# A change to a kernel

A Trainium2 kernel in raw Bass. Each change is traced through the code before it is run; then its result is given, and at the end why.

## The inputs

From the reference program:

~~~python
D_MODEL = 1024
BATCH = 1
SEQ = 512
DEPTH = 1
PLE_DIM = 256
HEAD_DIM = 64
A_Q_HEADS = 8
A_KV_HEADS = 2
A_GROUP = A_Q_HEADS // A_KV_HEADS
A_WINDOW = 128
B_HEADS = 8
B_PATTERNS = ((128, 1), (512, 4), (2048, 16))
N_HEADS_TOTAL = A_Q_HEADS + B_HEADS
A_Q = A_Q_HEADS * HEAD_DIM
A_KV = A_KV_HEADS * HEAD_DIM
B_W = B_HEADS * HEAD_DIM
D_IN = A_Q + 2 * A_KV + 3 * B_W
D_MIX = A_Q + B_W
D_FF = 2816
NUM_BUCKETS = 32
MAX_DISTANCE = 2048
BLOCK = 128
EPS = 1e-6
NEG_INF = -1e30
DEPTH_2 = 2
CTX_LEN = 256
GRID_W = 64
FOURIER_WIDTH = D_MODEL // 4
N_FOURIER_HEADS = 4
FOURIER_HEAD_DIM = FOURIER_WIDTH // N_FOURIER_HEADS
V_HEAD_DIM = 64
QK_NOPE_DIM = 64
QK_ROPE_DIM = 32
QK_HEAD_DIM = QK_NOPE_DIM + QK_ROPE_DIM
N_MLA_HEADS = (D_MODEL - FOURIER_WIDTH) // V_HEAD_DIM
MLA_WIDTH = N_MLA_HEADS * V_HEAD_DIM
Q_LORA_RANK = 384
KV_LORA_RANK = 128
MIX_WIDTH = FOURIER_WIDTH + MLA_WIDTH
IN_PROJ_WIDTH = FOURIER_WIDTH + Q_LORA_RANK + KV_LORA_RANK + QK_ROPE_DIM
def setup_inputs(seed=0):
    out = dict(first_inputs(seed))
    for name, value in second_inputs(seed + 1).items():
        if name != "x":
            out[name + "_2"] = value
    return out
def setup_inputs(seed=0):
    import zlib
    import numpy as np
    out = dict(_drawn_inputs(seed))
    spreads = {}
    factors = {'sinks': 8.0,
     'ffn2_pre_g': 2.878,
     'ffn2_post_g': 4.119,
     'ple_pre_g': 5.462,
     'ctx_2': 7.904,
     'c_ctx_2': 2.847,
     'b_ada_2': 3.662,
     'g_mix_2': 8.0,
     'b_fourier_2': 8.0,
     'g_q_a_2': 8.0,
     'w_q_b_2': 3.04,
     'g_kv_a_2': 8.0,
     'g_ffn_2': 8.0,
     'b_dw_2': 8.0,
     'g_final_2': 2.829}
    for name, (base, spread) in spreads.items():
        noise = np.random.default_rng([zlib.crc32(name.encode()), seed]).standard_normal(out[name].shape)
        drawn = base * np.exp(spread * noise) if base else spread * noise
        out[name] = __import__('jax').numpy.asarray(drawn.astype(out[name].dtype))
    for name, factor in factors.items():
        out[name] = (out[name] * factor).astype(out[name].dtype)
    return out
~~~

## The kernel

This version passes the check below. Parts that the changes do not touch are left out, as marked.

~~~python
from contextlib import ExitStack
import math
import numpy as np
import concourse.bass as bass
from concourse import mybir
F32 = mybir.dt.float32
F32R = mybir.dt.float32r
ALU = mybir.AluOpType
ACT = mybir.ActivationFunctionType
AX_X = mybir.AxisListType.X
P = 128
D = 1024
KD = D // P
TL, TC = 512, 256
DFF = 2816
KF = DFF // P
SLAB = 8 * P
RAW = 2
HL = 4
BODY = 4
HD = 64
N_BUCKETS = 32
NTAB = 640
NEG = -1e30
EPS = 1e-6
MLA_H, NOPE, ROPE = 12, 64, 32
MLA_SCALE = (NOPE + ROPE) ** -0.5
NMOD = 48
def bucket_tables():
# ... lines 30 to 32 left out
    half = N_BUCKETS // 2
# ... lines 34 to 65 left out
class Cols:
    def __init__(self):
        self.at, self.n = {}, 0
    def add(self, name, tiles):
        self.at[name] = self.n
        self.n += tiles
# ... lines 72 to 80 left out
class Role:
    def __init__(self, sem, primed=0):
        self.sem, self.n, self.primed = sem, primed, primed
    def span(self, units):
        s = Span(self.sem, self.n)
        self.n += units
        return s
class Span:
    def __init__(self, sem, base):
        self.sem, self.base = sem, base
# ... lines 91 to 100 stand in the diff
        fn(k % body, k // body)
def build(nc, d):
    ctx = ExitStack()
    with ctx:
# ... lines 105 to 107 left out
        def sb(name, shape, dt=F32, at=None):
            size = int(np.prod(shape[1:])) * 4
            if at is None:
                at = place["next"]
                place["next"] += (size + 31) // 32 * 32
                assert place["next"] <= top, name
            return nc.alloc_sbuf_tensor_at(name, shape, dt, offset=at)
        KB = 1024
# ... lines 116 to 134 left out
        XN = place["next"]
        xnh = sb("xnh", [P, KD, TL], F32R)
        xnl = sb("xnl", [P, KD, TL], F32R)
        HM = place["next"]
        hmh = sb("hmh", [P, KF, TL], F32R)
        hml = sb("hml", [P, KF, TL], F32R)
        SH = place["next"]
        sil = sb("sil", [P, TL])
# ... lines 143 to 153 stand in the diff
        f_hm = sb("f_hm", [P, KD, TL], at=HM + 72 * KB)
        nt2 = {k: sb("nt2_" + k, s, at=HM + o * KB) for k, s, o in
               (("sq", [P, 1, TL], 68), ("rstd", [P, TL], 70), ("tmp", [P, 1, TL], 86))}
        silu_c = sb("silu_c", [P, 2, D], at=CX)
# ... lines 158 to 161 left out
        tab = sb("tab", [P, 4, NTAB // 2], at=HM + 108 * KB)
# ... lines 163 to 171 left out
        sg = sb("sg", [P, KD, TL], at=HM)
        p_raw = sb("p_raw", [P, 2, TL], at=HM + 36 * KB)
        ph = sb("ph", [P, 2, TL], F32R, at=HM + 40 * KB)
        pl = sb("pl", [P, 2, TL], F32R, at=HM + 44 * KB)
# ... lines 176 to 194 left out
        yout = sb("yout", [P, KD, TL], at=XN)
        ps = ctx.enter_context(nc.psum_tensor("ps", [P, 8, TL], F32))
# ... lines 197 to 211 left out
        for name, primed in (
# ... lines 213 to 215 left out
                ("x", 0), ("xp", 0), ("cx", 4), ("fsb", 0), ("sq", 0), ("acc", 0), ("ss", 0), ("std", 0), ("rstd", 0),
                ("tmp", 0), ("xn_hi", 0), ("xn", 0), ("upd", 0), ("ev_a", 4), ("ev_d", 4),
                ("qst", 0), ("S", 0), ("mx", 0), ("negm", 0), ("exp", 0), ("rinv", 0),
                ("PT", 0), ("cp_a", 0), ("cp_d", 0), ("pv", 0), ("o", 0),
# ... lines 220 to 226 stand in the diff
            count[kind] += n
            return b
        def col(name, n=0):
            return cols[:, bass.ds(COLS.at[name] + n, 1)]
        hi_done, lo_done, used = r["slab_hi"].span(0), r["slab_lo"].span(0), r["slab_used"].span(0)
        def load(e, s0, i):
            e.wait_ge(*lo_done.on(s0 + BODY * i - RAW))
            e.dma_start(raw[:, s0 % RAW, :], d["ws"][bass.ds(s0 + BODY * i, 1)].rearrange("a p n -> (a p) n")) \
                .then_inc(raw_full[s0 % RAW], 16)
        def split_hi(e, s0, i=0):
            if isinstance(i, int) and s0 + BODY * i >= count["slabs"]:
                return
            e.wait_ge(raw_full[s0 % RAW], 16 * (s0 // RAW + 1) + 16 * (BODY // RAW) * i)
            e.wait_ge(*used.on(s0 + BODY * i - HL))
            e.activation(whi[:, s0 % HL, :], raw[:, s0 % RAW, :], ACT.Copy).then_inc(hi_done.sem, 1)
        def split_lo(e, s0, i=0):
            if isinstance(i, int) and s0 + BODY * i >= count["slabs"]:
                return
            e.wait_ge(*hi_done.on(s0 + BODY * i))
            e.tensor_tensor(wlo[:, s0 % HL, :], raw[:, s0 % RAW, :], whi[:, s0 % HL, :].bitcast(F32),
                            ALU.subtract).then_inc(lo_done.sem, 1)
        def slab(s0):
            return whi[:, s0 % HL, :], wlo[:, s0 % HL, :]
        def ring_act(e, base, n, evac=lambda j, i: None):
            def step(j, i):
                e.wait_ge(*used.on(base + BODY * i + j))
                evac(j, i)
                split_hi(e, base + j + HL, i)
            units(e, n, BODY, step)
        def ring_dve(e, base, n, evac=lambda j, i: None):
            def step(j, i):
                e.wait_ge(*used.on(base + BODY * i + j))
                evac(j, i)
                split_lo(e, base + j + HL, i)
            units(e, n, BODY, step)
        def ring_pe(e, base, n, mms):
            def step(j, i):
                e.wait_ge(*lo_done.on(base + BODY * i + j))
                mms(j, i, *slab(base + j)).then_inc(used.sem, 1)
            units(e, n, BODY, step)
        def mm3(e, out, a, b, start, stop):
            e.matmul(out, a[0], b[0], start=start, stop=False, skip_group_check=True)
            e.matmul(out, a[0], b[1], start=False, stop=False, skip_group_check=True)
            return e.matmul(out, a[1], b[0], start=False, stop=stop, skip_group_check=True)
        def blk(pair, b, n=P):
            return tuple(w[:, b * n:(b + 1) * n] for w in pair)
        def dense(e, out, w, acts, T, kb=KD, wait_k=None):
            for k in range(kb):
                if wait_k is not None:
                    wait_k(k)
# ... lines 277 to 282 stand in the diff
            LOADS = 6
            def __init__(self):
                self.const = r["const"].span(4)
                self.negs = r["negs"].span(1)
                self.silu = r["silu_c"].span(1)
                self.first = None
                self.mm, self.relx = r["tab_mm"].span(1), r["relx"].span(1)
                self.tsb = r["tab_sb"].span(1)
            def wait(self, e):
                e.wait_ge(s_setup, 16 * self.LOADS)
            def pool(self, e):
# ... lines 294 to 301 left out
                self.wait(e)
                e.tensor_copy(relx[:].rearrange("b (h r) -> b h r", r=16),
                              rel[:].unsqueeze(2).broadcast_to([N_BUCKETS + 1, 16, 16])).then_inc(self.relx.sem, 1)
            def act(self, e):
                for c in range(2):
                    load_x(e, c)
                for dst, src in ((cols[:], d["cols"]), (onehot[:], d["onehot"]), (rel[0:N_BUCKETS, :], d["rel_bias"]),
                                 (ident[:], d["ident"]), (negs[:, 0:8], d["sinks"].partition_broadcast(P)),
                                 (negs[:, 8:16], d["no_sinks"].partition_broadcast(P))):
# ... lines 311 to 327 stand in the diff
                m, a, b = ((0, 0, 3), (0, 3, 6), (0, 6, 8), (1, 0, 3), (1, 3, 6), (1, 6, 8))[part]
                src = tab[:, 2 * m:2 * m + 2, :].rearrange("p c x -> p (c x)").unsqueeze(1)
                dst = d["tables"][m].rearrange("h (r i) x -> (h r) i x", r=16)
                e.dma_start(dst[:, a:b, :], src.broadcast_to([P, b - a, NTAB])).then_inc(s_tab, 16)
            def pe(self, e):
                e.wait_ge(*self.const.on(3))
            def pe_rest(self, e):
                self.wait(e)
                e.wait_ge(*self.relx.on(0))
                for m in range(2):
                    for c in range(2):
                        mm = e.matmul(ps[:, 2 * m + c, 0:320], relx[:, P * m:P * m + P],
                                      onehot[:, m, c * 320:(c + 1) * 320], start=True, stop=True)
# ... lines 341 to 355 stand in the diff
                self.sq, self.ss = r["sq"].span(n), r["ss"].span(n)
                self.std, self.rs = r["std"].span(1), r["rstd"].span(1)
                if outs is not None:
                    self.tmp, self.hi, self.out = r["tmp"].span(n), r["xn_hi"].span(n), r["xn"].span(n)
                if plain is not None:
                    self.out = r["yout"].span(n)
            def act_squares(self, e, first=0, last=None):
                for n in range(first, self.n if last is None else last):
                    self.ready(e, n)
                    if n >= 4:
                        e.wait_ge(*self.ss.on(n - 4))
                    e.activation(self.t["sq"][:, n % 4, 0:self.T], self.srcs[n], ACT.Square).then_inc(self.sq.sem, 1)
            def pe_stats(self, e, first=0, last=None):
                for n in range(first, self.n if last is None else last):
                    e.wait_ge(*self.sq.on(n))
                    e.matmul(ps[:, self.bank, 0:self.T], ones[:], self.t["sq"][:, n % 4, 0:self.T], start=n == 0,
                             stop=n == self.n - 1, skip_group_check=True).then_inc(self.ss.sem, 1)
            def act_std(self, e, half=False):
                e.wait_ge(*self.ss.on(self.n - 1))
                f = 4.0 if half else 1.0
                e.activation(self.t["rstd"][:, 0:self.T], ps[:, self.bank, 0:self.T], ACT.Sqrt,
                             scale=f / self.dim, bias=eps[:, int(half):int(half) + 1]).then_inc(self.std.sem, 1)
# ... lines 378 to 383 stand in the diff
                    e.activation(self.outs[0][:, n, 0:self.T], self.t["tmp"][:, n % 2, 0:self.T], ACT.Identity,
                                 bias=self.shift(n)).then_inc(self.hi.sem, 1)
            def dve_tiles(self, e):
                e.wait_ge(*self.rs.on(0))
                def lo(n):
                    e.wait_ge(*self.hi.on(n))
                    e.scalar_tensor_tensor(out=self.outs[1][:, n, 0:self.T], in0=self.t["tmp"][:, n % 2, 0:self.T],
                                           scalar=self.shift(n), in1=self.outs[0][:, n, 0:self.T].bitcast(F32),
                                           op0=ALU.add, op1=ALU.subtract).then_inc(self.out.sem, 1)
# ... lines 393 to 395 left out
                    e.scalar_tensor_tensor(out=self.t["tmp"][:, n % 2, 0:self.T], in0=self.srcs[n],
                                           scalar=self.gain(n), in1=self.t["rstd"][:, 0:self.T],
                                           op0=ALU.mult, op1=ALU.mult).then_inc(self.tmp.sem, 1)
# ... lines 399 to 407 left out
        class Modulation:
            def __init__(self, l):
                self.l, self.first = l, take("ada", NMOD)
                self.prod, self.prod_d = r["prod"].span(NMOD), r["prod_d"].span(NMOD)
                self.acc = r["mod_acc"].span(2 * NMOD)
                self.mod, self.gain = r["mod"].span(1), r["gain"].span(4)
# ... lines 414 to 428 left out
            def finish(self, e):
                e.wait_ge(*self.acc.on(2 * NMOD - 1))
                l, c = self.l, COLS.at[f"b_ada{self.l}"]
                e.tensor_tensor(mod[:, l], mod[:, l], cols[:, c:c + NMOD].unsqueeze(2).broadcast_to([P, NMOD, 2]),
                                ALU.add).then_inc(self.mod.sem, 1)
                e.wait_ge(*self.mod.on(0))
                for st in range(2):
                    for w, (g0, g) in enumerate(((8, "g_mix"), (32, "g_ffn"))):
                        c = COLS.at[f"{g}{l}"]
                        e.scalar_tensor_tensor(out=gains[:, l, st, w, :], in0=mod[:, l, g0:g0 + KD, st], scalar=1.0,
                                               in1=cols[:, c:c + KD], op0=ALU.add, op1=ALU.mult) \
                            .then_inc(self.gain.sem, 1)
        class Tiles:
            def __init__(self, units_):
                self.units = units_
            def on(self, n):
# ... lines 445 to 524 stand in the diff
                if conv is not None:
                    self.yg, self.yv = r["yg"].span(KF), r["yv"].span(KF)
                    self.cg, self.cv = r["cg"].span(2 * KF), r["cv"].span(2 * KF)
            def pe(self, e):
                T, acts = self.T, (xnh, xnl)
# ... lines 530 to 538 stand in the diff
                def hid(m, q):
                    e.wait_ge(*self.h.on(m))
                    e.activation(hmh[:, bass.ds(m, 1), 0:T].rearrange("p a t -> p (a t)"), hbuf[:, q, 0:T],
                                 ACT.Copy).then_inc(self.h_hi.sem, 1)
                def evac(j, i):
                    q, m = j // 2, 2 * i + j // 2
# ... lines 545 to 551 stand in the diff
                        return
                    l = self.conv
                    y, ro, off = (yg, self.yg, 0) if j % 2 == 0 else (yv, self.yv, KF)
# ... lines 555 to 557 left out
                    if j % 2 == 1:
                        e.wait_ge(*self.cg.on(2 * m + 1))
                        e.wait_ge(*self.h.on(m - 1))
                        e.activation(sil[:, 0:T], yg[:, q, 0:T], ACT.Silu, bias=col(f"b_dw{l}", m)) \
                            .then_inc(self.sil.sem, 1)
                        split_hi(e, self.base + j + HL, i)
                        hid(m, q)
                def step(j, i):
                    e.wait_ge(*used.on(self.base + BODY * i + j))
# ... lines 567 to 569 left out
                    if self.mods is not None:
                        self.mods.act(e, BODY * i + j, j % 2)
                units(e, 2 * KF, BODY, step)
            def pool(self, e):
                if self.mods is not None:
# ... lines 575 to 587 stand in the diff
                    dst = (slice(None), bass.ds(m, 1), slice(0, T))
                    e.tensor_tensor(hml[dst].rearrange("p a t -> p (a t)"), hbuf[:, q, 0:T],
                                    hmh[dst].rearrange("p a t -> p (a t)").bitcast(F32),
                                    ALU.subtract).then_inc(self.h_lo.sem, 1)
                def conv(j, m, q):
# ... lines 593 to 595 left out
                    for k, (o, s, w) in enumerate(((slice(1, T), slice(0, T - 1), f"w_dw0{l}"),
# ... lines 597 to 599 left out
                        e.scalar_tensor_tensor(out=y[:, q, o], in0=ps[:, j, s], scalar=col(w, m + off), in1=y[:, q, o],
                                               op0=ALU.mult, op1=ALU.add).then_inc(dn.sem, 1)
                def step(j, i):
                    q, m = j // 2, 2 * i + j // 2
                    e.wait_ge(*used.on(self.base + BODY * i + j))
                    if self.conv is not None:
# ... lines 606 to 612 stand in the diff
                        else:
                            e.wait_ge(*self.cv.on(2 * m + 1))
                            make_h(m, q, yv[:, q, 0:T])
# ... lines 616 to 624 stand in the diff
            SH = KF // 2
            def __init__(self, T, gu, stream=None, gate=None, x_role=None):
                self.T, self.gu, self.gate = T, gu, gate
# ... lines 628 to 641 left out
            def bank(self, n):
# ... lines 643 to 687 left out
            def update(self, e, hf):
                xs, T = self.stream
# ... lines 690 to 692 left out
            def dve(self, e):
                def step(hf, b, j, i, k):
# ... lines 695 to 703 left out
                    if self.guest is not None and hf == 1 and isinstance(k, int) and k == 2:
                        self.guest.dve_rstd(e)
                        self.guest.dve_tiles(e)
                self.halves(e, step)
# ... lines 708 to 716 stand in the diff
                        e.wait_ge(*down.fsb.on(n))
# ... lines 718 to 724 stand in the diff
                self.down.pe(e)
                self.post.pe(e)
# ... lines 727 to 739 left out
        class Attention:
            def __init__(self, heads, tt, tiles, q, k, v, qst, p, pt, mix, dk, scale, ready, q0=0, kslot=None,
# ... lines 742 to 878 left out
            def __init__(self, mix, n, tt, outs, ready):
                self.mix, self.n, self.tt = mix, n, tt
                self.outs, self.ready = outs, ready
                self.mm, self.hi, self.out = r["mt_mm"].span(n), r["mt_hi"].span(n), r["mt"].span(n)
# ... lines 883 to 901 left out
        class Mixer1:
            EARLY, N, H, STEPS = 5, len(IN1), 16, 18
            BANKS = ((7,), (5,), (2,), (7,), (5,), (2,), (5,), (7,), (2, 5), (2, 5), (7, 5), (7, 5), (7,), (5,), (7,), (7,),
# ... lines 905 to 1161 left out
            def combine(self, e, h):
# ... lines 1163 to 1165 left out
                for u, qt, bank_done in self.order(h):
                    first, n = self.keys(h, qt)
                    at, g0 = self.p_at(h, qt), (3 - qt + first) * P
                    e.wait_ge(*self.S.on(bank_done))
                    e.tensor_tensor_reduce(out=sp[h % 2][:, at:at + n], in0=self.s_ap(h, qt), in1=strip[h % 2][:, g0:g0 + n],
                                           scale=-0.125, scalar=negs[:, h:h + 1], op0=ALU.add, op1=ALU.min,
# ... lines 1172 to 1226 left out
        class OutProj:
            guest = None
            def __init__(self, T, acts, ready, stream=None, gate=None, x_role=None):
                self.T, self.acts, self.ready, self.stream, self.gate = T, acts, ready, stream, gate
                self.base = take("slabs", KD)
                self.out = r["ev_a"].span(KD) if gate is None else r[x_role].span(KD)
            def pe(self, e):
                self.ready(e)
                def mms(j, i, hi, lo):
                    k = BODY * i + j
                    e.wait_ge(*self.out.on(k - 4))
                    return dense(e, ps[:, j, 0:self.T], (hi, lo), self.acts, self.T)
# ... lines 1239 to 1243 left out
            def act(self, e):
# ... lines 1245 to 1251 left out
                def evac(j, i):
                    n = BODY * i + j
                    e.activation(f_hm[:, bass.ds(n, 1), :].rearrange("p a t -> p (a t)"), ps[:, j, :],
                                 ACT.Identity, bias=col("b_out", n)).then_inc(self.out.sem, 1)
                ring_act(e, self.base, KD, evac)
            def dve(self, e):
                if self.gate is None:
                    return ring_dve(e, self.base, KD)
                xs, T = self.stream
                def evac(j, i):
                    n = BODY * i + j
                    xa = xs[:, bass.ds(n, 1), 0:T].rearrange("p a t -> p (a t)")
                    e.scalar_tensor_tensor(out=xa, in0=ps[:, j, 0:T], scalar=self.gate(n), in1=xa, op0=ALU.mult,
                                           op1=ALU.add).then_inc(self.out.sem, 1)
                ring_dve(e, self.base, KD, evac)
# ... lines 1267 to 1289 stand in the diff
                            mm = mm3(e, ps[:, n, :], blk(slab(self.base + KD + s), 2 * n + k), (ph[:, k, :], pl[:, k, :]),
                                     k == 0, k == 1)
                        mm.then_inc(self.e.sem if n < 3 else used.sem, 1)
            def act(self, e):
                e.wait_ge(*self.mods.gain.on(3))
# ... lines 1295 to 1320 stand in the diff
        class LatentIn:
            def __init__(self, T, xn, key0, rotate, full):
                self.T, self.tt, self.xn, self.key0, self.rotate, self.full = T, T // P, xn, key0, rotate, full
# ... lines 1324 to 1329 left out
            def cq_ready(self, e, c):
                e.wait_ge(*self.cq.on(c if self.full else 0))
            def pe(self, e):
                T, acts = self.T, (xnh, xnl)
# ... lines 1334 to 1389 left out
        class Fourier:
            def __init__(self, l, T, inp, nq, nkv):
# ... lines 1392 to 1474 left out
            def __init__(self, norm):
                self.norm = norm
# ... lines 1477 to 1486 left out
            def __init__(self, T, norm, rotate, four):
                self.T, self.norm, self.rotate, self.four = T, norm, rotate, four
                self.base = take("slabs", MLA_H // 2)
                self.a = r["ev_a"].span(MLA_H)
                self.v = r["q_add"].span(MLA_H if rotate else 0)
                self.rot = r["rot"].span(2 * MLA_H if rotate else 0)
# ... lines 1493 to 1531 left out
            def __init__(self, T, norm, key0, after=None):
                self.T, self.tt, self.norm, self.key0, self.after = T, T // P, norm, key0, after
                self.base = take("slabs", 2)
                n = MLA_H // 2 + self.tt
                self.vt = r["vt"].span(self.tt)
                self.a, self.v = r["ev_a"].span(n), r["ev_d"].span(n)
# ... lines 1538 to 1605 left out
        class Final:
            def __init__(self, ready):
                self.norm = Norm([x[:, n, :] for n in range(KD)], ready, TL, D, nt, lambda n: col("g_final", n),
                                 plain=yout)
# ... lines 1610 to 1621 left out
        class Keys:
            def __init__(self, l, x_ready, host):
# ... lines 1624 to 1646 left out
        class Mixer:
            def __init__(self, l, st, x_ready, std_free=lambda e: None, host=None):
                T, xs, key0 = ((TL, x, 0), (TC, cx, TL))[st]
# ... lines 1650 to 1652 left out
                zero = lambda n: col("zero", n)
# ... lines 1654 to 1665 left out
                def ready(e):
                    q_ready(e)
                    e.wait_ge(*kv.a.on(MLA_H // 2 + kv.tt - 1))
                    e.wait_ge(*kv.v.on(MLA_H // 2 + kv.tt - 1))
                    e.wait_ge(s_krope, 16 * spread)
# ... lines 1671 to 1678 left out
                acts = [(xnh[:, k, 0:T], xnl[:, k, 0:T]) for k in range(2)] + \
# ... lines 1680 to 1711 left out
        class LatentFfn:
            def __init__(self, l, st, x_done, host=None, whole=False):
# ... lines 1714 to 1720 stand in the diff
                self.gu.pe(e)
                self.down.pe(e)
# ... lines 1723 to 1730 left out
        setup = Setup()
        tables_view = d["tables"]
        strips_view = [bass.AP(tables_view.tensor, P * NTAB * h + P - 1, [[NTAB - 1, P], [1, TL]]) for h in range(16)]
        after = lambda sp: (lambda e, n: e.wait_ge(*sp.on(n)))
        ffn1 = Ffn(0, "ffn1_pre_g", "ffn1_post_g", lambda e, n: e.wait_ge(x_full[n // 2], 16), None)
        first_pre = ffn1.pre
        setup.first = first_pre.norm
        pre1 = PreNorm((x, TL), after(ffn1.post.out), lambda n: col("attn_pre_g", n), lambda n: col("zero", n), ffn1.post)
        mix1 = Mixer1(pre1.out)
        outp = OutProj(TL, [(q1[:, 2 * c, :], q1[:, 2 * c + 1, :]) for c in range(KD)],
# ... lines 1741 to 1749 stand in the diff
        c_ffn = LatentFfn(0, 1, c_mix.out.out, host=x_mix0.out)
        x_ffn0 = LatentFfn(0, 0, x_mix0.out.out, host=c_ffn.down, whole=True)
        c_kv = Keys(1, after(c_ffn.down.out), host=x_ffn0.down)
        x_mix1 = Mixer(1, 0, after(x_ffn0.down.out), host=c_kv.kv)
        x_ffn1 = LatentFfn(1, 0, x_mix1.out.out)
        last = Final(after(x_ffn1.down.out))
# ... lines 1756 to 1867 left out
    T = (TL, TC)[st]
# ... lines 1869 to 1956 left out
~~~

## The check

Each version is built for the chip and then run in the instruction-level simulator with its race detector on. The run must end, and the outputs must be finite and agree with the reference within bounds. A version can fail by a data race, a semaphore race, a deadlock, NaN or inf, wrong values, a read of memory that it has not written, or a refusal by the build. The simulator fills memory that was never written with NaN and refuses most reads of bytes that still belong to an earlier tile.

## Change 1, to the kernel above

~~~diff
--- before.py
+++ after.py
@@ -91,10 +91,12 @@
     def on(self, k):
         v = self.base + k + 1
         return self.sem, max(v, 0) if isinstance(v, int) else v
-def units(e, n, body, fn):
+def units(e, n, body, fn, peel=0):
+    for k in range(peel * body):
+        fn(k % body, k // body)
     full = n // body if n // body >= 2 else 0
     if full:
-        with e.Fori(0, full) as i:
+        with e.Fori(peel, full) as i:
             for j in range(body):
                 fn(j, i)
     for k in range(full * body, n):
@@ -143,11 +145,15 @@
         hbuf = sb("hbuf", [P, 2, TL])
         RP = place["next"]
         rope = sb("rope", [P, TL])
+        r2 = sb("r2", [P, TL], at=HM + 98 * KB)
+        gate = sb("gate", [P, TL], at=HM + 100 * KB)
+        up = sb("up", [P, TL], at=HM + 102 * KB)
         yg = sb("yg", [P, 2, TL], at=AR)
         yv = sb("yv", [P, 2, TL], at=AR + 4 * KB)
         rstd = sb("rstd", [P, TL], at=SH)
         tmp = sb("tmp", [P, 2, TL], at=SH + 2 * KB)
         nt = dict(sq=sb("nt_sq", [P, 4, TL], at=HM + 60 * KB), rstd=rstd, tmp=tmp)
+        nt_r2 = dict(nt, rstd=r2)
         fsb = sb("fsb", [P, 4, TL], at=XN)
         pn_ffn = dict(sq=sb("pf_sq", [P, 4, TL], at=XN + 8 * KB), rstd=rstd, tmp=tmp)
         pn_hm = dict(sq=sb("ph_sq", [P, 4, TL], at=HM + 48 * KB), rstd=rstd, tmp=tmp)
@@ -220,7 +226,7 @@
                 ("in_hi", 0), ("va_hi", 0), ("va_lo", 0), ("in_lo", 0), ("vz", 0), ("negs", 0), ("cmb", 0), ("snk", 0), ("scl", 0), ("pt_hi", 0), ("pt_lo", 0), ("o_hi", 0),
                 ("mt_mm", 0), ("mt_hi", 0), ("mt", 0), ("fin_hi", 0), ("fin", 0), ("pq_hi", 0), ("pq", 0),
                 ("f_mm", 0), ("f_hi", 0), ("f", 0), ("four_hi", 0), ("four", 0), ("cq", 0), ("kr", 0),
-                ("rot", 0), ("q_add", 0), ("vt", 0), ("p_hi", 0), ("p_lo", 0), ("e", 0), ("sg", 4), ("y", 0), ("yout", 0)):
+                ("rot", 0), ("q_add", 0), ("vt", 0), ("p_hi", 0), ("p_lo", 0), ("e", 0), ("sg", 4), ("gs", 4), ("us", 0), ("y", 0), ("yout", 0)):
             r[name] = Role(sem(name), primed)
         def take(kind, n):
             b = count[kind]
@@ -277,6 +283,14 @@
                 act = acts[k] if isinstance(acts, list) else tuple(a[:, k, 0:T] for a in acts)
                 mm = mm3(e, out, blk(w, k), act, k == 0, k == kb - 1)
             return mm
+        def dense_and_sums(e, out, w, pre):
+            norm = pre.norm
+            for at, k in enumerate(norm.order):
+                e.wait_ge(*norm.out.on(at))
+                mm = mm3(e, out, blk(w, k), (xnh[:, k, :], xnl[:, k, :]), at == 0, at == KD - 1)
+                if at < KD - 1:
+                    norm.pe_stats(e, at, at + 1)
+            return mm
         def load_x(e, c):
             e.dma_start(x[:, 2 * c:2 * c + 2, :], d["xT"][:, 2 * c:2 * c + 2, :]).then_inc(x_full[c], 16)
         class Setup:
@@ -311,17 +325,18 @@
                     e.dma_start(dst, src).then_inc(s_setup, 16)
                 e.dma_start(silu_c[:], d["c"].partition_broadcast(P)).then_inc(s_cload, 16)
                 e.wait_ge(*self.const.on(3))
-                self.first.act_squares(e)
+                self.wait(e)
                 for s in range(RAW):
+                    self.first.act_scaled(e, 4 * s, 4 * s + 4)
                     split_hi(e, s)
+                    if s == 0:
+                        e.wait_ge(*self.mm.on(0))
+                        e.activation(tab[:], ps[:, 0:4, 0:NTAB // 2], ACT.Copy, scale=8.0).then_inc(self.tsb.sem, 1)
             def act_rest(self, e):
-                self.wait(e)
-                e.wait_ge(*self.mm.on(0))
-                e.activation(tab[:], ps[:, 0:4, 0:NTAB // 2], ACT.Copy, scale=8.0).then_inc(self.tsb.sem, 1)
                 e.wait_ge(*self.tsb.on(0))
-                self.first.act_hi(e)
                 for s in range(RAW, HL):
                     split_hi(e, s)
+            def act_conditioning(self, e):
                 e.wait_ge(s_cload, 16)
                 e.activation(silu_c[:], silu_c[:], ACT.Silu).then_inc(self.silu.sem, 1)
             def act_store(self, e, part):
@@ -341,15 +356,18 @@
                 mm.then_inc(self.mm.sem, 1)
                 e.wait_ge(*self.tsb.on(0))
             def dve(self, e):
+                self.wait(e)
                 for s in range(RAW):
+                    for n in range(4 * s, 4 * s + 4):
+                        self.first.dve_scaled(e, n)
                     split_lo(e, s)
             def dve_rest(self, e):
                 for s in range(RAW, HL):
                     split_lo(e, s)
                 e.tensor_scalar(negs[:], negs[:], -1.0, None, ALU.mult).then_inc(self.negs.sem, 1)
         class Norm:
-            def __init__(self, srcs, ready, T, dim, t, gain=None, shift=None, outs=None, plain=None, bank=4):
-                self.bank = bank
+            def __init__(self, srcs, ready, T, dim, t, gain=None, shift=None, outs=None, plain=None, bank=4, order=None):
+                self.bank, self.order = bank, order or range(len(srcs))
                 self.srcs, self.ready, self.T, self.dim, self.t = srcs, ready, T, dim, t
                 self.gain, self.shift, self.outs, self.plain = gain, shift, outs, plain
                 n = self.n = len(srcs)
@@ -378,6 +396,20 @@
             def dve_rstd(self, e):
                 e.wait_ge(*self.std.on(0))
                 e.reciprocal(self.t["rstd"][:, 0:self.T], self.t["rstd"][:, 0:self.T]).then_inc(self.rs.sem, 1)
+            def act_scaled(self, e, first=0, last=None):
+                for at in range(first, self.n if last is None else last):
+                    n = self.order[at]
+                    self.ready(e, n)
+                    e.activation(self.outs[0][:, n, :], self.srcs[n], ACT.Copy, scale=self.gain(n)).then_inc(self.hi.sem, 1)
+                    if at >= 4:
+                        e.wait_ge(*self.ss.on(at - 4))
+                    e.activation(self.t["sq"][:, at % 4, :], self.srcs[n], ACT.Square).then_inc(self.sq.sem, 1)
+            def dve_scaled(self, e, at):
+                n = self.order[at]
+                e.wait_ge(*self.hi.on(at))
+                e.scalar_tensor_tensor(out=self.outs[1][:, n, :], in0=self.srcs[n], scalar=self.gain(n),
+                                       in1=self.outs[0][:, n, :].bitcast(F32), op0=ALU.mult,
+                                       op1=ALU.subtract).then_inc(self.out.sem, 1)
             def act_hi(self, e):
                 for n in range(self.n):
                     e.wait_ge(*self.tmp.on(n))
@@ -445,80 +477,94 @@
                 sp, k = self.units[n]
                 return sp.on(k)
         class PreNorm:
-            def __init__(self, stream, ready, gain, shift, post=None, std_free=lambda e: None, host=None, whole=False):
+            def __init__(self, stream, ready, gain, shift, post=None, std_free=lambda e: None, host=None, whole=False,
+                         late=False):
                 xs, T = stream
-                self.norm = Norm([xs[:, n, 0:T] for n in range(KD)], ready, T, D, pn_ffn if whole else nt, gain, shift,
-                                 (xnh, xnl))
+                self.late = late
+                self.norm = Norm([xs[:, n, 0:T] for n in range(KD)], ready, T, D,
+                                 nt_r2 if late else pn_ffn if whole else nt, gain, shift, (xnh, xnl),
+                                 order=post.order if late and post else None)
                 self.out, self.std_free = self.norm.out, std_free
                 self.stats, self.tiles = host is None, not whole
+                if late and post is not None:
+                    post.next = self.norm
                 if host is not None:
                     self.host, host.guest = host, self.norm
             def act(self, e):
                 if self is first_pre:
+                    setup.act_rest(e)
                     self.norm.act_std(e)
-                elif self.stats:
+                    return setup.act_conditioning(e)
+                if self.late:
+                    self.norm.act_scaled(e)
+                    return self.norm.act_std(e)
+                if self.stats:
                     self.norm.act_squares(e)
                     self.std_free(e)
                     self.norm.act_std(e)
-                if self is first_pre:
-                    setup.act_rest(e)
-                elif self.tiles:
+                if self.tiles:
                     self.norm.act_hi(e)
             def pe(self, e):
+                if self is first_pre:
+                    setup.pe_rest(e)
+                if self.late:
+                    return
                 if self.stats:
                     self.norm.pe_stats(e)
-                if self is first_pre:
-                    setup.pe_rest(e)
                 if not self.tiles:
                     e.wait_ge(*self.host.out.on(KD - 1))
             def dve(self, e):
+                if self is first_pre:
+                    setup.dve_rest(e)
                 if self.stats:
                     self.norm.dve_rstd(e)
-                if self is first_pre:
-                    setup.wait(e)
-                if self.tiles:
+                if self.tiles and not self.late:
                     self.norm.dve_tiles(e)
-                if self is first_pre:
-                    setup.dve_rest(e)
         class PostNorm:
-            POOL = (1, 3, 5)
-            def __init__(self, srcs, ready, t, gain, half, early=0):
+            def __init__(self, srcs, ready, t, gain, half, early=0, order=tuple(range(KD))):
                 self.norm = Norm(srcs, ready, TL, D, t, gain)
-                self.half, self.early, self.gain = half, early, gain
+                self.half, self.early, self.gain, self.order, self.next = half, early, gain, order, None
+                self.POOL = (order[1], order[3], order[5])
                 self.upd = r["upd"].span(KD)
                 on_dve, on_pool = r["x"].span(KD - len(self.POOL)), r["xp"].span(len(self.POOL))
-                dve_tiles = [n for n in range(KD) if n not in self.POOL]
+                dve_tiles = [n for n in order if n not in self.POOL]
                 self.out = Tiles([(on_pool, self.POOL.index(n)) if n in self.POOL else (on_dve, dve_tiles.index(n))
                                   for n in range(KD)])
             def act(self, e):
                 self.norm.act_squares(e, self.early)
                 self.norm.act_std(e, self.half)
             def add(self, e, n):
-                e.wait_ge(*self.upd.on(n))
-                e.tensor_tensor(x[:, n, :], x[:, n, :], self.norm.t["tmp"][:, n % 2, :], ALU.add) \
+                at = self.order.index(n)
+                e.wait_ge(*self.upd.on(at))
+                e.tensor_tensor(x[:, n, :], x[:, n, :], self.norm.t["tmp"][:, at % 2, :], ALU.add) \
                     .then_inc(self.out.units[n][0].sem, 1)
             def pe(self, e):
                 self.norm.pe_stats(e)
             def pool(self, e):
                 for n in self.POOL:
-                    if n > 1:
-                        e.wait_ge(*self.out.on(n - 2))
                     self.add(e, n)
             def dve(self, e):
                 m = self.norm
                 m.dve_rstd(e)
                 e.wait_ge(*m.rs.on(0))
-                for n in range(KD):
-                    if n >= 2:
-                        e.wait_ge(*self.out.on(n - 2))
-                    e.scalar_tensor_tensor(out=m.t["tmp"][:, n % 2, :], in0=m.srcs[n], scalar=self.gain(n),
+                for at, n in enumerate(self.order):
+                    if at >= 2:
+                        e.wait_ge(*self.out.on(self.order[at - 2]))
+                    e.scalar_tensor_tensor(out=m.t["tmp"][:, at % 2, :], in0=m.srcs[n], scalar=self.gain(n),
                                            in1=m.t["rstd"][:], op0=ALU.mult, op1=ALU.mult).then_inc(self.upd.sem, 1)
-                    if n >= 1 and n - 1 not in self.POOL:
-                        self.add(e, n - 1)
-                self.add(e, KD - 1)
+                    if at >= 1 and self.order[at - 1] not in self.POOL:
+                        self.add(e, self.order[at - 1])
+                    if at >= 2 and self.next is not None:
+                        self.next.dve_scaled(e, at - 2)
+                self.add(e, self.order[KD - 1])
+                if self.next is not None:
+                    self.next.dve_scaled(e, KD - 2)
+                    self.next.dve_scaled(e, KD - 1)
         class GateUp:
-            def __init__(self, T, xn, conv=None, mods=None):
-                self.T, self.xn, self.conv, self.mods = T, xn, conv, mods
+            def __init__(self, T, pre, conv=None, mods=None):
+                self.T, self.pre, self.xn, self.conv, self.mods = T, pre, pre.out, conv, mods
+                if pre.late:
+                    self.gs, self.us = r["gs"].span(KF), r["us"].span(KF)
                 self.base = take("slabs", 2 * KF)
                 self.sil, self.h = r["sil"].span(KF), r["h"].span(KF)
                 self.h_hi, self.h_lo = r["h_hi"].span(KF), r["h_lo"].span(KF)
@@ -530,9 +576,21 @@
                 def mms(j, i, hi, lo):
                     if j % 2 == 0:
                         e.wait_ge(*self.h.on(2 * i + j // 2 - 2))
+                    if self.pre.late:
+                        if j == 0 and isinstance(i, int):
+                            return dense_and_sums(e, ps[:, j, :], (hi, lo), self.pre)
+                        mm = dense(e, ps[:, j, :], (hi, lo), acts, T)
+                        return mm
                     mm = dense(e, ps[:, j, 0:T], (hi, lo), acts, T,
                                wait_k=(lambda k: e.wait_ge(*self.xn.on(k))) if j == 0 else None)
                     return mm
+                if self.pre.late:
+                    def first(j, i):
+                        e.wait_ge(*lo_done.on(self.base + BODY * i + j))
+                        mms(j, i, *slab(self.base + j)).then_inc(used.sem, 1)
+                        if j == 0 and isinstance(i, int):
+                            self.pre.norm.pe_stats(e, KD - 1)
+                    return units(e, 2 * KF, BODY, first, 1)
                 ring_pe(e, self.base, 2 * KF, mms)
             def act(self, e):
                 T = self.T
@@ -545,7 +603,8 @@
                     if self.conv is None:
                         if j % 2 == 0:
                             e.wait_ge(*self.h.on(m - 1))
-                            e.activation(sil[:, 0:T], ps[:, j, 0:T], ACT.Silu).then_inc(self.sil.sem, 1)
+                            e.wait_ge(*self.gs.on(m))
+                            e.activation(sil[:, 0:T], gate[:], ACT.Silu).then_inc(self.sil.sem, 1)
                         else:
                             split_hi(e, self.base + j + HL, i)
                             hid(m, q)
@@ -575,13 +634,13 @@
                     self.mods.pool(e)
             def dve(self, e):
                 T = self.T
-                def make_h(m, q, up):
+                def make_h(m, q, val):
                     e.wait_ge(*self.sil.on(m))
                     e.wait_ge(*self.h_lo.on(m - 2))
                     if self.conv is None:
-                        e.tensor_tensor(hbuf[:, q, 0:T], sil[:, 0:T], up, ALU.mult).then_inc(self.h.sem, 1)
+                        e.tensor_tensor(hbuf[:, q, 0:T], sil[:, 0:T], val, ALU.mult).then_inc(self.h.sem, 1)
                     else:
-                        e.scalar_tensor_tensor(out=hbuf[:, q, 0:T], in0=up, scalar=col(f"b_dw{self.conv}", m + KF),
+                        e.scalar_tensor_tensor(out=hbuf[:, q, 0:T], in0=val, scalar=col(f"b_dw{self.conv}", m + KF),
                                                in1=sil[:, 0:T], op0=ALU.add, op1=ALU.mult).then_inc(self.h.sem, 1)
                 def lo(m, q):
                     e.wait_ge(*self.h_hi.on(m))
@@ -606,7 +665,9 @@
                         conv(j, m, q)
                     if j % 2 == 1:
                         if self.conv is None:
-                            make_h(m, q, ps[:, j, 0:T])
+                            e.tensor_tensor(up[:], ps[:, j, :], r2[:], ALU.mult).then_inc(self.us.sem, 1)
+                            e.wait_ge(*self.us.on(m))
+                            make_h(m, q, up[:])
                             if self.mods is not None:
                                 self.mods.dve(e, BODY * i + j, j % 2)
                             split_lo(e, self.base + j + HL, i)
@@ -616,9 +677,14 @@
                             split_lo(e, self.base + j + HL, i)
                         lo(m, q)
                     else:
+                        if self.conv is None:
+                            e.wait_ge(*self.sil.on(m - 1))
+                            e.tensor_tensor(gate[:], ps[:, j, :], r2[:], ALU.mult).then_inc(self.gs.sem, 1)
                         if self.mods is not None:
                             self.mods.dve(e, BODY * i + j, j % 2)
                         split_lo(e, self.base + j + HL, i)
+                if self.pre.late:
+                    e.wait_ge(*self.pre.norm.rs.on(0))
                 units(e, 2 * KF, BODY, step)
         class Down:
             guest = None
@@ -708,9 +774,9 @@
                 if self.gate is not None:
                     self.update(e, 1)
         class Ffn:
-            def __init__(self, l, pre_gain, post_gain, ready, post):
-                self.pre = PreNorm((x, TL), ready, lambda n: col(pre_gain, n), lambda n: col("zero", n), post)
-                gu = self.gu = GateUp(TL, self.pre.out, mods=Modulation(l))
+            def __init__(self, l, pre_gain, post_gain, ready, post, order=tuple(range(KD))):
+                self.pre = PreNorm((x, TL), ready, lambda n: col(pre_gain, n), lambda n: col("zero", n), post, late=True)
+                gu = self.gu = GateUp(TL, self.pre, mods=Modulation(l))
                 down = self.down = Down(TL, gu)
                 def f_ready(e, n):
                     if n < 4:
@@ -718,7 +784,7 @@
                     else:
                         e.wait_ge(*used.on(down.base + 2 * Down.SH - 1))
                 srcs = [fsb[:, n, :] if n < 4 else ps[:, n - 4, :] for n in range(KD)]
-                self.post = down.post = PostNorm(srcs, f_ready, pn_ffn, lambda n: col(post_gain, n), True, 4)
+                self.post = down.post = PostNorm(srcs, f_ready, pn_ffn, lambda n: col(post_gain, n), True, 4, order)
             def pe(self, e):
                 self.pre.pe(e)
                 self.gu.pe(e)
@@ -1267,23 +1333,28 @@
                 if self.guest is not None:
                     self.guest.dve_rstd(e)
         class Embed:
-            def __init__(self, xn, mods):
-                self.xn, self.mods = xn, mods
+            def __init__(self, pre, mods):
+                self.pre, self.mods = pre, mods
+                self.gs = r["gs"].span(KD)
                 self.base = take("slabs", 10)
                 self.e = r["e"].span(6)
                 self.sg, self.y = r["sg"].span(KD), r["y"].span(KD)
                 self.p_hi, self.p_lo = r["p_hi"].span(1), r["p_lo"].span(1)
             def pe(self, e):
-                def mms(j, i, hi, lo):
-                    e.wait_ge(*self.sg.on(BODY * i + j - 4))
-                    return dense(e, ps[:, j, :], (hi, lo), (xnh, xnl), TL,
-                                 wait_k=(lambda k: e.wait_ge(*self.xn.on(k))) if j == 0 else None)
-                ring_pe(e, self.base, KD, mms)
+                for n in range(KD):
+                    e.wait_ge(*lo_done.on(self.base + n))
+                    if n >= 4:
+                        e.wait_ge(*self.gs.on(n - 4))
+                    if n == 0:
+                        dense_and_sums(e, ps[:, 0, :], slab(self.base), self.pre).then_inc(used.sem, 1)
+                        self.pre.norm.pe_stats(e, KD - 1)
+                    else:
+                        dense(e, ps[:, n % 4, :], slab(self.base + n), (xnh, xnl), TL).then_inc(used.sem, 1)
                 e.wait_ge(*self.p_lo.on(0))
                 for s in range(2):
                     e.wait_ge(*lo_done.on(self.base + KD + s))
                     for n in range(4):
-                        e.wait_ge(*self.sg.on(4 + n))
+                        e.wait_ge(*self.gs.on(4 + n))
                         if s:
                             e.wait_ge(*self.y.on(n))
                         for k in range(2):
@@ -1295,26 +1366,31 @@
                 for dst, src in ((cx, d["ctxT"]), (rope, d["rope"])):
                     e.dma_start(dst[:], src).then_inc(s_block2, 16)
                 e.dma_start(p_raw[:], d["pT"]).then_inc(s_pload, 16)
-                def gate(j, i):
-                    n = BODY * i + j
-                    e.activation(sg[:, n, :], ps[:, j, :], ACT.Sigmoid).then_inc(self.sg.sem, 1)
-                for h in range(2):
-                    ring_act(e, self.base + 4 * h, 4, lambda j, i: gate(j, h))
-                    if h == 0:
+                for n in range(KD):
+                    e.wait_ge(*self.gs.on(n))
+                    e.activation(sg[:, n, :], sg[:, n, :], ACT.Sigmoid).then_inc(self.sg.sem, 1)
+                    split_hi(e, self.base + n + HL)
+                    if n == 3:
                         e.wait_ge(s_pload, 16)
                         e.activation(ph[:], p_raw[:], ACT.Copy).then_inc(self.p_hi.sem, 1)
                 ring_act(e, self.base + KD, 2)
             def dve(self, e):
-                ring_dve(e, self.base, 4)
-                e.wait_ge(*self.p_hi.on(0))
-                e.tensor_tensor(pl[:], p_raw[:], ph[:].bitcast(F32), ALU.subtract).then_inc(self.p_lo.sem, 1)
-                ring_dve(e, self.base + 4, 4)
+                e.wait_ge(*self.pre.norm.rs.on(0))
+                for n in range(KD):
+                    e.wait_ge(*used.on(self.base + n))
+                    e.tensor_tensor(sg[:, n, :], ps[:, n % 4, :], r2[:], ALU.mult).then_inc(self.gs.sem, 1)
+                    split_lo(e, self.base + n + HL)
+                    if n == 3:
+                        e.wait_ge(*self.p_hi.on(0))
+                        e.tensor_tensor(pl[:], p_raw[:], ph[:].bitcast(F32), ALU.subtract).then_inc(self.p_lo.sem, 1)
                 for s in range(2):
                     for n in range(4):
                         if n < 3:
                             e.wait_ge(*self.e.on(3 * s + n))
                         else:
                             e.wait_ge(*used.on(self.base + KD + s))
+                        if s == 0:
+                            e.wait_ge(*self.sg.on(4 * s + n))
                         e.tensor_tensor(f_hm[:, 4 * s + n, :], sg[:, 4 * s + n, :], ps[:, n, :], ALU.mult) \
                             .then_inc(self.y.sem, 1)
                     split_lo(e, self.base + KD + s + HL)
@@ -1714,7 +1790,7 @@
                 T, xs = ((TL, x), (TC, cx))[st]
                 self.pre = PreNorm((xs, T), lambda e, n: e.wait_ge(*x_done.on(n)), lambda n: gains[:, l, st, 1, n:n + 1],
                                    lambda n: mod[:, l, 24 + n, st:st + 1], None, lambda e: None, host, whole)
-                self.gu = GateUp(T, self.pre.out, conv=l)
+                self.gu = GateUp(T, self.pre, conv=l)
                 self.down = Down(T, self.gu, (xs, T), lambda n: mod[:, l, 40 + n, st:st + 1], ("x", "cx")[st])
             def pe(self, e):
                 self.pre.pe(e)
@@ -1741,9 +1817,9 @@
                        lambda e: e.wait_ge(*mix1.o.on(KD - 1)))
         f_tiles = [f_hm[:, n, :] for n in range(KD)]
         post1 = PostNorm(f_tiles, after(outp.out), pn_hm, lambda n: col("attn_post_g", n), False)
-        ffn2 = Ffn(1, "ffn2_pre_g", "ffn2_post_g", after(post1.out), post1)
-        pre2 = PreNorm((x, TL), after(ffn2.post.out), lambda n: col("ple_pre_g", n), lambda n: col("zero", n), ffn2.post)
-        emb = Embed(pre2.out, ffn2.gu.mods)
+        ffn2 = Ffn(1, "ffn2_pre_g", "ffn2_post_g", after(post1.out), post1, (4, 5, 6, 7, 0, 1, 2, 3))
+        pre2 = PreNorm((x, TL), after(ffn2.post.out), lambda n: col("ple_pre_g", n), lambda n: col("zero", n), ffn2.post, late=True)
+        emb = Embed(pre2, ffn2.gu.mods)
         post2 = PostNorm(f_tiles, after(emb.y), pn_hm, lambda n: col("ple_post_g", n), False)
         c_mix = Mixer(0, 1, lambda e, n: e.wait_ge(s_block2, 32), lambda e: e.wait_ge(*post2.out.on(KD - 1)))
         x_mix0 = Mixer(0, 0, after(post2.out), host=c_mix.out)
~~~

### Trace

1. The hunks in order.
 - `units` gains `peel`: the first `peel*body` units run in Python, then `Fori(peel, full)`.
 - New buffers `r2`, `gate`, `up` sit at HM+98, 100 and 102 KB, 2 KB each; `nt_r2` is `nt` with `rstd=r2`.
 - Roles `gs` (primed 4) and `us` are added.
 - `dense_and_sums` interleaves the bank-0 product with ones-matmuls into bank 4.
 - Setup moves the `tab` copy and the `SILU`, and uses `act_scaled`/`dve_scaled`.
 - Norm gains `order`, `act_scaled`, `dve_scaled`.
 - PreNorm gains `late`; PostNorm gains `order` and `next`.
 - GateUp multiplies banks by `r2` into `gate`/`up`.
 - Ffn, Embed and the instances follow.

2. The algebra. Late form: xn = x·g as hi/lo, product, then times rstd per token. `shift` for these norms is `col("zero", n)`, so dropping it is exact. `r2` is [P, TL], equal on all partitions since `ones` sums over partitions; output ps[:, j, :] has tokens on the free axis. `silu(gate·r)` and `up·r` are right. In Embed, sigmoid of the scaled value is right.

3. Bytes at HM. `hmh` is KF·TL·4 = 22·2 KB = 44 KB, so hmh spans HM..+44 and `hml` +44..+88. 98..104 KB lies past both, in what follows: SH = HM+88 KB. `sil` is 2 KB (88–90), and `hbuf` 4 KB if nothing else lies between; RP and `rope` follow. Lines 143–153 show `hbuf`, `RP`, `rope` directly after the left-out part near `sil`; `tmp` at SH+2 KB is 4 KB. So sil 88–90, hbuf somewhere 90–94, `rope` 94–96 if directly next. In the diff context the order is SH, sil, then line 143 `hbuf`: lines 141–142 are `SH`, `sil`, so hbuf is 90–94, rope 94–96. Then 96 KB onward is the unallocated tail, where `tab` (HM+108) also lies; `tab` is 4·320·4 = 5 KB, to 113. Do 98–104 KB meet others? `rstd` at SH = 88–90 is `sil`, `tmp` 90–94 is `hbuf`. Those aliases explain why r2 is separate: sil would destroy rstd. Other tenants of 96+ KB are in left-out lines (158–194), and their lifetimes cannot be shown here.

4. nt sq: HM+60..68 KB, inside `hml` (tiles 8–11). In late norms `act_scaled` writes sq before `hml` is refilled by this FFN; pe_stats reads it during the first unit. `hml` tile 8 is written at unit 17, after the last `pe_stats` by the DVE path rs. Fine. The previous user of hml, for pre2: ffn2's Down reads hml; its end precedes x updates. Fine. For Embed: `sg` at HM..+16 KB, `ph` +40..44, `pl` +44..48, `f_hm` +72..88, sq 60–68: disjoint. For ffn2 pre, post1's `pn_hm` sq is 48–56 and f_hm 72–88; disjoint from 60–68 and r2.

5. xnh/xnl against `fsb` and `pn_ffn` sq. XN: xnh 16 KB (XN..+16), xnl +16..+32. `fsb` = XN..+8 KB, tiles 0–3; pn_ffn sq at +8..+16, tiles 4–7 of xnh. In pre2, `next` writes xnh[n] in order (4,5,6,7,0,1,2,3) while ffn2.post still reads fsb. Position 0 writes xnh[4] at XN+8 KB, over sq slot 0. Sq was consumed before act_std. Act waits x out(4), after the update. Good. Position 4 writes xnh[0] over fsb[0]; `ready(e, 0)` waits post.out(0), the add for x[0], after the DVE read fsb[0] into tmp. Each fsb[n] is read before out(n). So the permutation is right for these bytes. For post1 the sources are f_hm, order natural; xnh free since OutProj read mixed acts elsewhere. ffn1: no post.

6. Order inside `Norm.pe_stats` and PostNorm's own statistics. PostNorm's Norm keeps `order` default range; `ready(e, n)` and srcs natural. Right. pe_stats(at) start at n==0; `norm.pe_stats(e, at, at+1)` after product k at. Bank 0 and bank 4 are different, so the start flags do not interact.
 Does bank 4 remain free? For ffn2.post the srcs are ps banks 0–3 for n≥4, and its own stats are in bank 4: std read by Act before. The late norm's product writes bank 0 at position 0, `ps[:, 0]`, while f source 4 is ps bank 0. In pre2, Embed pe unit 0 waits norm.out(0), i.e. dve_scaled(0), after hi(0), after post.out(4). DVE read ps[0] for n=4 at position 0 already. Banks 1–3 for n=1..3 in Embed: PE reaches n=1 after all 8 norm.out, hence after all adds. Good: bank 0 is a reason for the order. Bank 4 `start` at position 0: post's act_std read bank 4 before rstd, before upd. Good.

7. Deadlock in the chain of DVE/Act/PE/Pool at PostNorm with next. DVE position at: waits out(order[at-2]); writes tmp, adds at-1 if not Pool's, then at≥2 calls dve_scaled(at-2), which waits hi(at-2). Act's act_scaled(at-2) waits out(order[at-2]), met already. For at-2≥4 act waits ss(at-2-4) after writing hi but before sq. For hi(5), Act must have passed position 4's ss(0) wait: PE stats(0) needs out(0) (dve_scaled(0)) and, for the PE, slab lo_done of the base. split_lo for that base was done in earlier rings (HL ahead). PE then product(1) needs out(1), and so on: hi(6) needs ss(1), following out(1). DVE has done those. Closes.
 PE stats at=7 is left for after: `pe_stats(e, KD-1)` runs after unit 0. ss(3) needed for sq(7): done within. Act std waits ss(7). Good.

8. Pool: the wait `out(n-2)` was removed. Pool's adds at positions 1, 3, 5 wait upd(at); upd(3) is issued after DVE waited out(order[1]). The count on xp is in POOL order, one engine; upd implies order. tmp slot reuse: DVE at=3 waits out(order[1]), the Pool's. Good. `POOL=(order[1],…)` = (5,7,1); dve_tiles = (4,6,0,2,3). `next.dve_scaled` reads x[n] written by Pool through hi(at), since Act waited out; transitive. Act waiting is via its own semaphore wait, then hi increments. Good.

9. `add` at at≥1: order[at-1] not in POOL: positions 0, 2, 4, 6, then 7. on_dve order matches.

10. Setup. Act: `act_scaled(0..4)` waits setup for cols, x_full, writes hi, sq. Then split_hi(0), wait mm, tab, then act_scaled(4..8): at=4 waits ss(0). PE must run: Setup.pe waits const(3); then PreNorm.pe runs pe_rest, which waits setup, relx, multiplies the tables into banks 0–3, and `e.wait_ge(*self.tsb.on(0))`. Act's tab copy precedes the ss wait and needs mm only. Then PE goes to GateUp unit 0: `lo_done(base)`: slab base 0; split_lo(0) on DVE comes after dve_scaled(0..3), which need hi(0..3). Met. Then stats(0..). DVE next does dve_scaled(4): waits hi(4); Act writes hi(4) before its ss wait. hi(5) needs ss(0): PE product(0), out(0) yes. Good.
 split_hi(1) on Act follows sq(7), whose ss(3) is met. DVE split_lo(1) after dve_scaled(7). Then Act act_rest: tsb wait, split_hi(2): raw slot 0 refilled after lo_done(0); fine. act_std waits ss(7): PE pe_stats(7) after unit 0. Good. The `tab` store: act_store itself has no wait; act_rest's wait on tsb comes before it on Act. act_conditioning after act_std; silu(c) at CX is for Modulation. DVE dve_rest: split_lo(2),(3), negs, then dve_rstd.
 Is ffn1 norm's Setup.dve reaching before the PreNorm.dve? Yes; act_squares had the same position. eps and ones are covered by const on Act; PE waits const(3).

11. GateUp loop. PE: units with peel 1: 2·22 = 44 units, full 11; trips j 0–3 i=0 in Python, then Fori(1, 11). split waits are peel-free elsewhere. `isinstance(i, int)` in the loop is false. Tail none.
 Bank waits: PE j even waits h(2i+j/2−2). For j=0, i: h(2i−2) covers up in bank 1 and gate in bank 0 for m=2i−2, since h follows `gs` through sil and `us` through DVE's own wait. For j=2, h(2i−1). Banks 0–3 j=1: covered by the j=0 wait. Good; Modulation is partly unseen but unchanged.
 DVE j even: used; wait sil(m−1) before overwriting `gate`; write, gs; Act waits h(m−1) (sil free) and gs(m), Silu; DVE j odd: up; `up` read by make_h on DVE itself: the WAR against its predecessor h(m−1): make_h(m−1) read `up`, and the next up write two units later on the same queue; between them PE and Act waits: gate(m) write, but is h(m−1) known done? sil(m) waited in make_h only afterwards; up write waits nothing on h(m−1) directly except through `used` (PE waits h(m−2)). However lo(m−1) on DVE waits h_hi(m−1), which follows h(m−1). Closed.

12. Primed. `gs` primed 4: Role base n starts at 0; Span.on uses base+k+1 without primed. The primed value is apparently handled by on(), with `sg` primed 4 used for waits at n−4: the printed `on` returns base + k + 1 and never adds primed, and Role stores it, while the left-out lines could set the role's count or increment the semaphore. Embed's waits on gs: n≥4 guards gs.on(n−4). - Correction to step 12's first claim: `Role` sets `self.n` to `primed`, so the first base is 4 and `on` counts above the priming. The code that raises the primed semaphores is left out; `sg` uses the same tuple field, so `gs` enters by the same route.

13. Embed's tail. PE formerly waited sg(4+n) before reusing banks; now it waits gs(4+n), correct since DVE is the bank's reader. But sg must be sigmoid-complete when DVE multiplies. `if s == 0: e.wait_ge(*self.sg.on(4*s+n))` covers only sg(0..3). What orders sg(4..7) for s=1? Between the halves DVE runs `split_lo(e, self.base + KD + s + HL)` with s=0, slab base+12, which waits hi_done(base+12). Act issues that split in `ring_act(e, self.base + KD, 2)`, step 0, after Sigmoid(7) and split_hi(base+11). The Trainium skill calls ScalarE a strict FIFO, and semaphore counts such as hi.on(k) already need in-order completions there. The early return is not taken, as the latent layers take many later slabs. So the order holds indirectly; this is the thinnest link.
 Act's in-place Sigmoid waits gs(n), so there is no read-before-write. `y` then feeds post2 as before.

14. r2 lifetimes: Act Sqrt writes r2, DVE reciprocal, `rs`, and DVE waits rs before its first use. The next writer's ss waits follow x updates that follow every read of r2. Operands: each DVE product with `r2` has one PSUM input, and `up`, `gate`, `r2` are SBUF fp32. `ACT.Copy` with a [P,1] scale fits the skill's pointer scale; no [P,1] bias is given.

15. Values: hi rounds x·g, lo is x·g minus hi, so the three-product scheme is kept. Half scaling stays in PostNorm only. GateUp with `conv` never touches gs or us.

16. Weighing. No certain fault appears. The residual doubts are hidden tenants of HM+98..104 KB and the in-order reading of Act in step 13. The riskiest access is DVE's read of sg[4..7], closed by split_lo's hi_done wait on slab base+12. The forecast is a pass.

Verdict before the run: it passes the check (chance of passing: 70 in 100).

### Result

The version deadlocked.

~~~text
DeadlockException: Deadlock detected!
simulate(): machine quiescent with 62 timeline(s) still parked — deadlock:
  core 0 I-10900: parked on SemWait { wait: SyncWait { sync_type: semaphore, id: 147, ant_name: Some("tmp"), wait_mode: sem_ge_imm, wait_value: Some(9), wait_reg: None }, receive_overhead_ns: 8 }
  core 0 I-1322: parked on SemWait { wait: SyncWait { sync_type: semaphore, id: 149, ant_name: Some("xn"), wait_mode: sem_ge_imm, wait_value: Some(9), wait_reg: None }, receive_overhead_ns: 29 }
[cut]
~~~

## Trying a fix

The first printed line is parked on `tmp` at 9, the second on `xn` at 9; the rest is cut. `Norm` reserves `n` `tmp` counts, one per source, whenever `outs` is given: eight for `ffn1.pre`. `ffn1.pre` now runs `act_scaled` and `dve_scaled`, and neither increments `tmp`. So `pre1` gets base 8, and `act_hi` asks for 8 + 0 + 1 = 9 while the semaphore still starts from 0. `dve_tiles` can raise it only a little before `lo` waits for `hi`, so the two engines wait on each other. The `xn` wait follows: `ffn1.pre` supplies 8, and `pre1` never supplies the ninth. `late=True` set this off; `ffn2.pre` and `pre2` reserve the same unused counts. A late norm must reserve none. The shared constructor, where `nt_r2` marks late norms, mends all three.

~~~diff
--- before.py
+++ after.py
@@ -375,5 +375,6 @@
                 self.std, self.rs = r["std"].span(1), r["rstd"].span(1)
                 if outs is not None:
-                    self.tmp, self.hi, self.out = r["tmp"].span(n), r["xn_hi"].span(n), r["xn"].span(n)
+                    self.tmp = r["tmp"].span(0 if t is nt_r2 else n)
+                    self.hi, self.out = r["xn_hi"].span(n), r["xn"].span(n)
                 if plain is not None:
                     self.out = r["yout"].span(n)
~~~

With empty `tmp` spans for the three late norms, `pre1` starts at base 0 and its first wait asks for 1, which `dve_tiles` supplies. Later norms count on from there. The `xn_hi` and `xn` spans remain full because both late methods increment them. No buffer or wait moves. The remaining risk is a fault in the parts after `pre1`, such as an unseen tenant of HM+98 to 104 KB or the indirect order on `sg`; a pass is more likely. Chance of passing: 83 in 100.

The patched version passed the check.

The run confirms the count: the patched version passed the check, though it was not run on a chip. The patch cures the fault for all three late norms, adds no wait and gives up nothing of the change. "A late norm must reserve none" is too strict: reserving eight and incrementing eight would also balance. That `dve_tiles` raises `tmp` "only a little" before `lo` waits rests on left-out lines.

## Why change 1 failed

The rule comes from the code: `Role.span` advances `self.n`, so a span that receives fewer increments than it reserves leaves every later base on that role too high. Before the change `dve_tiles` paid for these spans. Without the repair, the shortfall would grow to 24 after `pre2`.

A chip would hang too: the wait cannot be met, a cause the Trainium skill's page on debugging hangs lists.

The trace in hindsight. No step visited `self.tmp, self.hi, self.out = r["tmp"].span(n), r["xn_hi"].span(n), r["xn"].span(n)`. Step 1 lists only "Norm gains `order`, `act_scaled`, `dve_scaled`". Step 7 traced the late chain for deadlock through `hi`, `ss` and `out`, and step 10 did so for setup; neither computed the counts at which a later norm on the same roles would start. Listing which roles the late methods increment, against those the constructor reserves, would have shown the gap. `if self.tiles and not self.late` shows that the producer was dropped.

Step 12 opened by saying that Role base n starts at 0. Its own correction is right: `self.sem, self.n, self.primed = sem, primed, primed` gives `gs` a first base of 4.

Step 16's "No certain fault appears" is false. The two doubts it kept, the tenants of HM+98 to 104 KB and the order in step 13, are not what the message reports, and the patched version passed with both left as they were.

To carry over. When a change gives an object a new path that skips an old producer, compare every count its constructor reserves with the increments the new path issues, and then compute the first wait of the next object on the same counter.
